# A change to a kernel

A Trainium2 kernel in Tile. Each change is traced through the code before it is run; then its result is given, and at the end why.

## The inputs

From the reference program:

~~~python
D_MODEL = 1024
BATCH = 1
SEQ = 512
DEPTH = 1
RET_HEADS = 4
RET_DK = 128
RET_DV = 128
RET_CHUNK = 128
ROPE_BASE = 10000.0
ATT_Q_HEADS = 8
ATT_KV_HEADS = 2
ATT_GROUP = ATT_Q_HEADS // ATT_KV_HEADS
ATT_HEAD_DIM = 64
WINDOW = 128
ATT_BLOCK = 128
NUM_BUCKETS = 32
MAX_DISTANCE = 128
N_EXPERTS = 32
TOP_K = 4
D_FF = D_MODEL
SWIGLU_ALPHA = 1.702
SWIGLU_LIMIT = 7.0
MOE_BLOCK = 128
PLE_DIM = 256
EPS = 1e-5
RET_WIDTH = RET_HEADS * RET_DV
ATT_WIDTH = ATT_Q_HEADS * ATT_HEAD_DIM
MIX_WIDTH = RET_WIDTH + ATT_WIDTH
IN_SIZES = (RET_HEADS * RET_DK, RET_HEADS * RET_DK, RET_HEADS * RET_DV, RET_WIDTH,
            ATT_Q_HEADS * ATT_HEAD_DIM, ATT_KV_HEADS * ATT_HEAD_DIM, ATT_KV_HEADS * ATT_HEAD_DIM)
IN_WIDTH = sum(IN_SIZES)
kernel_name = "hymba_retention_swa_sinks_moe_ple"
_drawn_inputs = setup_inputs
def setup_inputs(seed: int = 0) -> dict:
    key = jax.random.key(seed)
    ks = jax.random.split(key, 24)
    def nrm(k, shape, scale):
        return jax.random.normal(k, shape, jnp.float32) * scale
    return {
        "x": nrm(ks[0], (BATCH, SEQ, D_MODEL), 1.0),
        "p": nrm(ks[1], (DEPTH, BATCH, SEQ, PLE_DIM), 1.0),
        "positions": (jnp.arange(SEQ, dtype=jnp.int32)[None, :]
                      + jax.random.randint(ks[2], (BATCH, 1), 0, 1024, jnp.int32)),
        "rel_bias_table": nrm(ks[3], (NUM_BUCKETS, ATT_Q_HEADS), 0.5),
        "g_mix_norm": 1.0 + nrm(ks[4], (DEPTH, D_MODEL), 0.01),
        "w_in": nrm(ks[5], (DEPTH, D_MODEL, IN_WIDTH), D_MODEL ** -0.5),
        "b_in": nrm(ks[6], (DEPTH, IN_WIDTH), 0.01),
        "ret_norm_g": 1.0 + nrm(ks[7], (DEPTH, RET_HEADS, RET_DV), 0.01),
        "att_sinks": nrm(ks[8], (DEPTH, ATT_Q_HEADS), 0.5),
        "w_out": nrm(ks[9], (DEPTH, MIX_WIDTH, D_MODEL), MIX_WIDTH ** -0.5),
        "g_moe_norm": 1.0 + nrm(ks[10], (DEPTH, D_MODEL), 0.01),
        "w_router": nrm(ks[11], (DEPTH, D_MODEL, N_EXPERTS), D_MODEL ** -0.5),
        "b_router": nrm(ks[12], (DEPTH, N_EXPERTS), 0.01),
        "w_up": nrm(ks[13], (DEPTH, N_EXPERTS, D_MODEL, 2 * D_FF), D_MODEL ** -0.5),
        "b_up": nrm(ks[14], (DEPTH, N_EXPERTS, 2 * D_FF), 0.01),
        "w_down": nrm(ks[15], (DEPTH, N_EXPERTS, D_FF, D_MODEL), D_FF ** -0.5),
        "b_down": nrm(ks[16], (DEPTH, N_EXPERTS, D_MODEL), 0.01),
        "w_ple_gate": nrm(ks[17], (DEPTH, D_MODEL, D_MODEL), D_MODEL ** -0.5),
        "w_ple_proj": nrm(ks[18], (DEPTH, PLE_DIM, D_MODEL), PLE_DIM ** -0.5),
        "g_ple_norm": 1.0 + nrm(ks[19], (DEPTH, D_MODEL), 0.01),
        "g_final": 1.0 + nrm(ks[20], (D_MODEL,), 0.01),
    }
def setup_inputs(seed=0):
    import zlib
    import numpy as np
    out = dict(_drawn_inputs(seed))
    spreads = {}
    factors = {'ret_norm_g': 17.658,
     'att_sinks': 200.0,
     'b_router': 9.798,
     'b_up': 28.083,
     'b_down': 116.868,
     'g_ple_norm': 200.0,
     'g_final': 200.0,
     'g_mix_norm': 3.163,
     'b_in': 3.503,
     'g_moe_norm': 15.839}
    for name, (base, spread) in spreads.items():
        noise = np.random.default_rng([zlib.crc32(name.encode()), seed]).standard_normal(out[name].shape)
        drawn = base * np.exp(spread * noise) if base else spread * noise
        out[name] = __import__('jax').numpy.asarray(drawn.astype(out[name].dtype))
    for name, factor in factors.items():
        out[name] = (out[name] * factor).astype(out[name].dtype)
    return out
~~~

## The kernel

This version passes the check below. Parts that the changes do not touch are left out, as marked.

~~~python
import math
from contextlib import ExitStack, nullcontext
from types import SimpleNamespace
import numpy as np
import concourse.bass as bass
import concourse.tile as tile
from concourse import bass_utils, mybir
from concourse._compat import with_exitstack
F32 = mybir.dt.float32
F32R = mybir.dt.float32r
BF16 = mybir.dt.bfloat16
I32 = mybir.dt.int32
# ... lines 13 to 15 left out
AX = mybir.AxisListType
PSUM = bass.MemoryType.PSUM
DRAM = bass.MemoryType.DRAM
P = 128
S = 512
NT = S // P
D = 1024
KD = D // P
E = 32
FF = 1024
HR = 4
NEG = -1.0e30
EPS = 1e-5
ALPHA = 1.702
LIMIT = 7.0
S_MAX = float(ALPHA * LIMIT / (1.0 + math.exp(-ALPHA * LIMIT)))
CAP = 96
RAW1, RAW2, RAW3 = 3, 5, 4
# ... lines 34 to 40 stand in the diff
CAPS = 64
def _constants():
    c = np.zeros((P, C_N), np.float64)
    r = np.arange(P)
    c[:, C_ID:C_ID + P] = np.eye(P)
    c[:, C_CAUS:C_CAUS + P] = r[:, None] <= r[None, :]
    c[:, C_IOTA:C_IOTA + P] = r[None, :] - FAR
    c[:, C_TRI:C_TRI + P] = r[:, None] < r[None, :]
    for j in range(383):
        dist = 255 - j
        if 0 <= dist < 128:
            if dist < 16:
                b = dist
            else:
                nf = np.float32(dist)
                b = 16 + int(np.float32(np.log(np.float32(nf / np.float32(16)))) / np.float32(math.log(8.0)) * np.float32(16))
                b = min(b, 31)
            c[b, C_REV + j] = 1.0
        else:
            c[32, C_REV + j] = NEG
    half = np.arange(64, dtype=np.float32)
    c[:, C_INV:C_INV + 64] = (np.float64(10000.0) ** (-(half / np.float32(64)).astype(np.float64)))[None, :]
    t = (np.arange(NT)[None, :, None] * P + r[:, None, None] + 1).astype(np.float64)
    g = 1.0 - 2.0 ** (-5.0 - np.arange(HR))
    c[:, C_KS:C_KS + 16] = (g[None, None, :] ** (-t) * 128.0 ** -0.5).reshape(P, 16)
    c[:, C_OS:C_OS + 16] = (g[None, None, :] ** t).reshape(P, 16)
    c[:, C_SGN] = np.where(r % 64 < 32, 1.0, -1.0)
    c[:, C_IO32:C_IO32 + E] = np.arange(E)[None, :]
    c[:, C_SEL:C_SEL + E] = np.tile(np.eye(E), (4, 1))
    for i in range(NT):
        c[:, C_VB + 2 * i] = i * P - 512
# ... lines 72 to 84 stand in the diff
                 att_sinks, w_out, g_moe_norm, w_router, b_router, w_up, b_up, w_down, b_down,
                 w_ple_gate, w_ple_proj, g_ple_norm, g_final, consts, out):
    nc = tc.nc
    x, p = x[0], p[0, 0]
    w_in, w_out, w_router = w_in[0], w_out[0], w_router[0]
    w_up, w_down, b_up, b_down = w_up[0], w_down[0], b_up[0], b_down[0]
    w_ple_gate, w_ple_proj = w_ple_gate[0], w_ple_proj[0]
    x_v = x.rearrange("(i p) d -> p i d", p=P)
    dram = ctx.enter_context(tc.tile_pool(name="dram", bufs=1, space=DRAM))
# ... lines 94 to 99 stand in the diff
        kw = {}
        if space is not None:
            kw["space"] = space
        if side is not None:
            kw["side"] = side
        return stack.enter_context(tc.tile_pool(name=name, bufs=bufs, reuse_waits="tile", **kw))
    const = pool(ctx, "const")
    rawp = pool(ctx, "rawp", RAW1)
    whp = pool(ctx, "whp", 3)
    wlp = pool(ctx, "wlp", 3)
    small = pool(ctx, "small", 3)
    cst = const.tile([P, C_REV], F32, name="cst")
    nc.scalar.dma_start(out=cst[:, 0:P], in_=consts[:, 0:P])
    ident = cst[:, C_ID:C_ID + P]
    R = SimpleNamespace(eid={})
# ... lines 115 to 118 left out
    def split(raw, parts=None, dst=None):
# ... lines 120 to 126 left out
        for src, to in parts:
            R.split_act = nc.scalar.activation(to(wh), src(raw), AF.Copy)
            R.split_dve = nc.vector.tensor_tensor(out=to(wl), in0=src(raw), in1=to(wh).bitcast(F32), op=ALU.subtract)
# ... lines 130 to 136 left out
        nc.sync.dma_start(out=t.rearrange("p (k c) -> p k c", k=8),
                          in_=w_in[:, 2560:2816].rearrange("(k p) c -> p k c", p=P))
    def w_ret(h, k0):
        def load(t):
            tv = t.rearrange("p (k s c) -> p k s c", k=4, s=4)
            src = w_in[k0 * P:(k0 + 4) * P, :].rearrange("(k p) c -> p k c", p=P)
            for s in range(4):
                c0 = s * 512 + h * P
                nc.sync.dma_start(out=tv[:, :, s, :], in_=src[:, :, c0:c0 + P])
        return load
    def expert_of(w, t):
# ... lines 148 to 154 stand in the diff
            nc.sync.dma_start(out=t, in_=expert_of(w_up, e)[k * P:(k + 1) * P, :])
        return load
    def w_down_piece(e, f):
        def load(t):
            nc.sync.dma_start(out=t.rearrange("p (k c) -> p k c", k=2),
                              in_=expert_of(w_down, e)[f * 2 * P:(f + 1) * 2 * P, :].rearrange("(k p) c -> p k c", p=P))
        return load
    def w_proj_piece(t):
        nc.sync.dma_start(out=t.rearrange("p (k c) -> p k c", k=2),
                          in_=w_ple_proj.rearrange("(k p) c -> p k c", p=P))
# ... lines 165 to 181 left out
    def prefetch(after=None):
        if free and state["next"] < min(len(pieces), state["limit"]):
            t, pl_ = raw_tile()
            if after is not None:
                nc.scalar.activation(t[:, 0:1], after[:, 0:1], AF.Copy)
# ... lines 187 to 201 left out
    def bcast(pl_, src, n, name, eng=None, bufs=1):
        t = pl_.tile([P, n], F32, name=name, bufs=bufs)
        (eng or nc.gpsimd).dma_start(out=t, in_=src.rearrange("(o n) -> o n", o=1).broadcast_to([P, n]))
        return t
    def rstd(ss, n, width, mul=None, table=False):
        v = small.tile([P, width], F32, name=f"rs_v{width}")
        y = small.tile([P, width], F32, name=f"rs_y{width}")
        t = small.tile([P, width], F32, name=f"rs_t{width}")
# ... lines 210 to 216 left out
        else:
            nc.vector.tensor_scalar(y.bitcast(I32), v.bitcast(I32), -0.5, float(0x5f3759df), op0=ALU.mult, op1=ALU.add)
# ... lines 219 to 227 left out
        if not table:
            vyy()
            w = small.tile([P, width], F32, name=f"rs_w{width}")
# ... lines 231 to 236 left out
    def sumsq(src, junk):
        ss = small.tile([P, 1], F32, name="ss")
        nc.scalar.activation(junk, src, AF.Square, accum_out=ss)
        return ss
    def split_ps(t, hi, lo):
        nc.scalar.activation(hi, t, AF.Copy)
        return nc.vector.tensor_tensor(out=lo, in0=t, in1=hi.bitcast(F32), op=ALU.subtract)
    def split_t(tp, src, hi, lo, n=KD):
        for g in range(0, n, 4):
            m = min(4, n - g)
            t = tp.tile([P, 4, P], F32, name="tp")
            for j in range(m):
                nc.tensor.transpose(out=t[:, j, :], in_=src[:, (g + j) * P:(g + j + 1) * P], identity=ident)
            ins = split_ps(t[:, 0:m, :], hi[:, g:g + m, :], lo[:, g:g + m, :])
        return ins
    def mm3(o, lhs, rhs, first, last):
# ... lines 253 to 255 left out
        nc.tensor.matmul(o, lhsT=ah, rhs=bl, start=False, stop=last)
    def mm4(o, lhs, rhs, first, last):
        for a, b in ((0, 0), (1, 0), (0, 1)):
            for k in range(4):
                nc.tensor.matmul(o, lhsT=lhs(k)[a], rhs=rhs(k)[b], start=(first and (a, b, k) == (0, 0, 0)),
                                 stop=(last and (a, b, k) == (0, 1, 3)))
# ... lines 262 to 270 left out
    tp = pool(px, "tpp", 2, PSUM)
# ... lines 272 to 278 left out
    bias_c = const.tile([P, 16], F32, name="bias_c")
    pos_i = const.tile([P, NT], I32, name="pos_i")
# ... lines 281 to 290 left out
    warm = small.tile([P, 1], F32, name="warm", bufs=1)
    nc.vector.memset(warm, 1.0)
    nc.scalar.activation(warm, warm, AF.Sqrt)
    nc.scalar.dma_start(out=cst[:, P:C_REV], in_=consts[:, P:C_REV])
    nc.gpsimd.dma_start(out=pos_i, in_=positions[0].rearrange("(i p) -> p i", p=P))
    sink_b = bcast(const, att_sinks[0], 8, "sink_b")
    for i in range(NT):
# ... lines 298 to 300 left out
        split_t(tp, xn, xh[:, :, i * P:(i + 1) * P], xl[:, :, i * P:(i + 1) * P])
# ... lines 302 to 315 left out
    nc.gpsimd.dma_start(out=rng_b, in_=ret_norm_g.rearrange("o h d -> o (h d)").broadcast_to([P, 512]))
    def side_tables():
        rev_c = at2.tile([P, 512], F32, name="s_sb")[:, 0:384]
        nc.scalar.dma_start(out=rev_c, in_=consts[:, C_REV:C_N])
        tab = at2.tile([P, 512], F32, name="pT")[:, 0:P]
        nc.vector.memset(tab, 0.0)
        nc.vector.memset(tab[32:33, :], 1.0)
        tab8 = small.tile([32, 8, 1], F32, name="tab8", bufs=1)
        nc.gpsimd.dma_start(out=tab8, in_=rel_bias_table.rearrange("b (h o) -> b h o", o=1))
        nc.vector.tensor_copy(out=tab[0:32, :].rearrange("p (h r) -> p h r", r=16), in_=tab8.broadcast_to([32, 8, 16]))
# ... lines 326 to 331 left out
        t = tp.tile([P, 4, P], F32, name="tp")
        nc.tensor.transpose(out=t[:, 0, :], in_=vec, identity=ident)
        nc.vector.tensor_copy(out=bias_c, in_=t[:, 0, 0:16])
        t = tp.tile([P, 4, P], F32, name="tp")
        nc.tensor.matmul(t[:, 0:3, :], lhsT=tab, rhs=rev_c, start=True, stop=True)
        rev = at2.tile([P, 512], F32, name="s_sb")[:, 0:384]
        nc.vector.tensor_copy(out=rev, in_=flat(t[:, 0:3, :]))
        nc.gpsimd.dma_start(out=rev_d, in_=rev.rearrange("p (o j) -> p o j", o=1).broadcast_to([P, 8, 384]))
        nc.gpsimd.dma_start(out=band, in_=bass.AP(tensor=rev_d.tensor, offset=rev_d.offset + 127,
                                                  ap=[[383, P], [P * 384, 8], [1, 256]]))
    def attention_in():
# ... lines 343 to 350 left out
        t = tp.tile([P, 4, P], F32, name="tp")
        for i in range(NT):
            nc.tensor.transpose(out=t[:, i, :], in_=avT[:, i * P:(i + 1) * P], identity=ident)
# ... lines 354 to 366 left out
    def rotary_tables():
        pos_f = small.tile([P, NT], F32, name="pos_f", bufs=1)
        nc.vector.tensor_copy(out=pos_f, in_=pos_i)
        ang = rp.tile([P, 2, 256], F32, name="qkT").rearrange("p a b -> p (a b)")[:, 0:256].rearrange("p (i d) -> p i d", i=NT)
        for i in range(NT):
            nc.vector.tensor_scalar(ang[:, i, :], cst[:, C_INV:C_INV + 64], pos_f[:, i:i + 1], None, op0=ALU.mult)
# ... lines 373 to 377 left out
        for dst, shift in ((sin, 0.0), (cos, 0.25)):
# ... lines 379 to 392 left out
            with tc.issue_after(R.sqrt.ins):
                nc.scalar.activation(dst, red, AF.Sin)
        nc.vector.tensor_scalar(nsin, sin, -1.0, None, op0=ALU.mult)
    def attention(nb):
# ... lines 397 to 399 left out
        for kv in range(2):
            rows = slice(kv * 64, kv * 64 + 64)
            o_ps = oap.tile([P, 4, P], F32, name="o_ps")
            sm = small.tile([P, 4], F32, name="sm")
            mx = small.tile([P, 4], F32, name="mx")
            nmx = small.tile([P, 4], F32, name="nmx")
            for gp in range(2):
                h0 = kv * 4 + gp * 2
                g2 = slice(gp * 2, gp * 2 + 2)
                s_ps = sps.tile([P, 512], F32, name="s_ps").rearrange("p (a b) -> p a b", a=2)
                for g in range(2):
                    nc.tensor.matmul(s_ps[:, g, 0:nk * P], lhsT=aqT[rows, gp * 2 + g, nb * P:(nb + 1) * P],
                                     rhs=akT[rows, k0:k0 + nk * P], start=True, stop=True)
# ... lines 413 to 416 left out
                nc.vector.tensor_reduce(out=mx[:, g2], in_=s_sb[:, :, 0:nk * P], op=ALU.max, axis=AX.X)
                nc.vector.tensor_tensor(out=mx[:, g2], in0=mx[:, g2], in1=sink_b[:, h0:h0 + 2], op=ALU.max)
                nc.vector.tensor_scalar(nmx[:, g2], mx[:, g2], -1.0, None, op0=ALU.mult)
                for g in range(2):
                    c = gp * 2 + g
                    nc.scalar.activation(s_sb[:, g, 0:nk * P], s_sb[:, g, 0:nk * P], AF.Exp, bias=nmx[:, c:c + 1],
                                         accum_out=sm[:, c:c + 1])
                t = tp.tile([P, 4, P], F32, name="tp")
                for g in range(2):
                    for kb in range(nk):
                        nc.tensor.transpose(out=t[:, g * nk + kb, :], in_=s_sb[:, g, kb * P:(kb + 1) * P], identity=ident)
                pT = at2.tile([P, 512], F32, name="pT").rearrange("p (a b) -> p a b", a=4)
                nc.any.tensor_copy(out=pT[:, 0:2 * nk], in_=t[:, 0:2 * nk])
                for g in range(2):
                    for kb in range(nk):
                        nc.tensor.matmul(o_ps[:, gp * 2 + g, 0:64], lhsT=pT[:, g * nk + kb, :],
                                         rhs=av[:, k0 // P + kb, rows], start=(kb == 0), stop=(kb == nk - 1))
            es = small.tile([P, 4], F32, name="es")
            nc.vector.tensor_tensor(out=es, in0=sink_b[:, kv * 4:kv * 4 + 4], in1=mx, op=ALU.subtract)
            nc.scalar.activation(es, es, AF.Exp)
            nc.vector.tensor_tensor(out=es, in0=es, in1=sm, op=ALU.add)
            nc.vector.reciprocal(out=es, in_=es)
            nc.vector.tensor_tensor(
                out=o_sb[:, kv * 256:(kv + 1) * 256].rearrange("p (g d) -> p g d", g=4),
                in0=o_ps[:, :, 0:64], in1=es.rearrange("p (g o) -> p g o", o=1).broadcast_to([P, 4, 64]), op=ALU.mult)
        split_t(tp, o_sb, mix[nb][0][:, 4:8, :], mix[nb][1][:, 4:8, :], n=4)
    caus = cst[:, C_CAUS:C_CAUS + P]
    ks = cst[:, C_KS:C_KS + 16].rearrange("p (i h) -> p i h", h=HR)
    osc = cst[:, C_OS:C_OS + 16].rearrange("p (i h) -> p i h", h=HR)
    b_v = b_in[0:1, 0:2048].rearrange("o (s c) -> o s c", s=4)
    def retention(h):
        bias = rp.tile([P, 4, P], F32, name="bias", bufs=1)
        nc.gpsimd.dma_start(out=bias, in_=b_v[:, :, h * P:(h + 1) * P].broadcast_to([P, 4, P]))
# ... lines 450 to 452 left out
        for grp in range(2):
            i0 = grp * 2
            u = rp.tile([P, 2, 512], F32, name="u")
            for ii in range(2):
                tok = slice((i0 + ii) * P, (i0 + ii + 1) * P)
# ... lines 458 to 466 left out
            i2 = slice(i0, i0 + 2)
            for t_o, t_i, tab_ in ((0, 1, nsin), (1, 0, sin)):
                nc.gpsimd.tensor_tensor(
                    out=rbv[:, :, :, t_o, :], in0=uv[:, :, :, t_i, :],
                    in1=tab_[:, i2].rearrange("p i (o d) -> p i o d", o=1).broadcast_to([P, 2, 2, 64]), op=ALU.mult)
            nc.vector.tensor_tensor(
                out=ra.rearrange("p i (a d) -> p i a d", a=4), in0=u[:, :, 0:256].rearrange("p i (a d) -> p i a d", a=4),
                in1=cos[:, i2].rearrange("p i (o d) -> p i o d", o=1).broadcast_to([P, 2, 4, 64]), op=ALU.mult)
            nc.vector.tensor_tensor(out=ra, in0=ra, in1=rb, op=ALU.add)
            t = tp.tile([P, 4, P], F32, name="tp")
            for a in range(2):
                for ii in range(2):
                    nc.tensor.transpose(out=t[:, a * 2 + ii, :], in_=ra[:, ii, a * P:(a + 1) * P], identity=ident)
            qkT = rp.tile([P, 2, 256], F32, name="qkT")
            nc.scalar.activation(flat(qkT), flat(t), AF.Copy)
            vs = rp.tile([P, 2, P], F32, name="vs")
            nc.gpsimd.tensor_tensor(out=vs, in0=u[:, :, 256:384], in1=ks[:, i2, h:h + 1].broadcast_to([P, 2, P]),
# ... lines 484 to 486 left out
            nc.gpsimd.tensor_tensor(
                out=gt, in0=gt, in1=rng_b[:, h * P:(h + 1) * P].rearrange("p (o d) -> p o d", o=1).broadcast_to([P, 2, P]),
                op=ALU.mult)
            o_ps = orp.tile([P, 4, P], F32, name="or_ps")
            for ii in range(2):
                n = i0 + ii
                cs = slice(ii * P, (ii + 1) * P)
# ... lines 494 to 509 left out
            ss = small.tile([P, 2], F32, name="ss2")
            for ii in range(2):
                junk = rp.tile([P, P], F32, name="junk", bufs=1)
                nc.scalar.activation(junk, o_ps[:, ii, :], AF.Square, scale=osc[:, i0 + ii, h:h + 1],
# ... lines 514 to 516 left out
            nc.vector.tensor_tensor(out=y, in0=o_ps[:, 0:2, :], in1=rs.rearrange("p (i o) -> p i o", o=1).broadcast_to([P, 2, P]),
                                    op=ALU.mult)
            nc.vector.tensor_tensor(out=y, in0=y, in1=gt, op=ALU.mult)
            t = tp.tile([P, 4, P], F32, name="tp")
            for ii in range(2):
                nc.tensor.transpose(out=t[:, ii, :], in_=y[:, ii, :], identity=ident)
# ... lines 523 to 537 left out
    rt = pool(right, "rt", side="right")
# ... lines 539 to 544 left out
    R.bias = rt.tile([P, 1536], F32R, name="bias")
    sv = b_raw[:, 0:1024].rearrange("p (c t) -> p c t", t=2)[:, :, 1]
    nc.gpsimd.tensor_scalar(sv, sv, 1.0, None, op0=ALU.add)
    b_hi = whp.tile([P, 2048], F32R, name="wh")
    nc.scalar.activation(b_hi[:, 0:1536], b_raw[:, 0:1536], AF.Copy)
    for r0 in (0, 64):
        nc.gpsimd.memset(b_raw[r0:r0 + E, 0:1536], 0.0)
    nc.vector.scalar_tensor_tensor(R.bias, in0=b_hi[:, 0:1536].bitcast(F32), scalar=cst[:, C_SGN:C_SGN + 1],
                                   in1=b_raw[:, 0:1536], op0=ALU.mult, op1=ALU.add)
    state["limit"] = n_moe
    while free:
        prefetch()
    free.append(b_pool)
    prefetch()
# ... lines 559 to 569 stand in the diff
    nc.gpsimd.memset(same, 0.0)
    for v in range(2):
        nc.gpsimd.memset(same[v * 64:v * 64 + 64, v * 64:v * 64 + 64], 1.0)
# ... lines 573 to 588 stand in the diff
        eng.tensor_copy(out=v[..., 4], in_=r0)
        eng.tensor_tensor(out=r1, in0=r0, in1=v[..., 4], op=ALU.subtract)
        eng.tensor_copy(out=v[..., 5], in_=r1)
    tl = pool(px, "tl", 2, side="right")
    h1 = tl.tile([P, NT, D], F32, name="h1", bufs=1)
    for i in range(NT):
        nc.gpsimd.dma_start(out=h1[:, i, :], in_=x_v[:, i, :])
    g_moe = xe[1]
    nc.gpsimd.dma_start(out=g_moe, in_=g_moe_norm[0].rearrange("(o n) -> o n", o=1).broadcast_to([P, D]))
    b_rt = bcast(tl, b_router[0], E, "b_rt")
    wr = tl.tile([P, KD, E], F32, name="wr", bufs=1)
    nc.gpsimd.dma_start(out=wr, in_=w_router.rearrange("(k p) e -> p k e", p=P))
# ... lines 601 to 607 stand in the diff
        top_f = small.tile([P, 4], F32, name="top_f")
        nv = small.tile([P, 1], F32, name="nv")
        gk = small.tile([P, 4], F32, name="gk")
        gs = small.tile([P, 1], F32, name="gs")
# ... lines 612 to 618 stand in the diff
        nc.vector.tensor_reduce(out=msk, in_=oh.rearrange("p k e -> p e k"), op=ALU.add, axis=AX.X)
        nc.vector.tensor_copy(out=msk_b[:, i, :], in_=msk)
        nc.gpsimd.tensor_scalar(nv, top_v[:, 0:1], -1.0, None, op0=ALU.mult)
# ... lines 622 to 627 stand in the diff
            nc.tensor.matmul(o, lhsT=ones_b, rhs=msk_b[:, j, :], start=(j == 0), stop=False)
        nc.tensor.matmul(o, lhsT=tri_b, rhs=msk_b[:, i, :], start=(i == 0), stop=True)
        nc.vector.scalar_tensor_tensor(posm[:, i, :], in0=msk, scalar=-FAR, in1=o, op0=ALU.mult, op1=ALU.add)
        nc.vector.tensor_scalar(v_all[:, i, 0:2, 2], o[:, 0:2], -1.0, None, op0=ALU.mult)
        og = tl.tile([P, 4, E], F32, name="og", bufs=1)
        nc.gpsimd.tensor_tensor(out=og, in0=oh, in1=gk.rearrange("p (k o) -> p k o", o=1).broadcast_to([P, 4, E]), op=ALU.mult)
        nc.vector.tensor_reduce(out=gates[:, i, :], in_=og.rearrange("p k e -> p e k"), op=ALU.add, axis=AX.X)
        fill_v(v_all[:, i, 0:2], None, gates[:, i, 0:2], tl.tile([P, 2], F32, name="r0"), tl.tile([P, 2], F32, name="r1"),
               nc.gpsimd)
    lg = tl.tile([P, NT, E], F32, name="lg", bufs=1)
    hs = [[None, None] for _ in range(NT)]
    for c in range(2):
        cs = slice(c * 512, (c + 1) * 512)
        ws = {1: next_piece(), 0: next_piece()}
        for i in range(NT):
            tok = slice(i * P, (i + 1) * P)
# ... lines 644 to 652 left out
            t = tp.tile([P, 4, P], F32, name="tp")
            for j in range(4):
                k = c * 4 + j
                nc.tensor.transpose(out=t[:, j, :], in_=h1[:, i, k * P:(k + 1) * P], identity=ident)
            hs[i][c] = small.tile([P, 1], F32, name="hs", bufs=8)
            ht = tl.tile([P, 4, P], F32, name="hT")
            nc.scalar.activation(flat(ht), h1[:, i, cs], AF.Square, scale=1.0 / 32.0, accum_out=hs[i][c])
            nc.scalar.activation(ht, t, AF.Copy)
# ... lines 661 to 665 left out
            else:
                nc.vector.tensor_tensor(out=lg[:, i, :], in0=o, in1=lg[:, i, :], op=ALU.add)
                xn = tl.tile([P, D], F32, name="xn")
                for cc in range(2):
                    cs = slice(cc * 512, (cc + 1) * 512)
                    nc.gpsimd.tensor_tensor(out=xn[:, cs], in0=h1[:, i, cs], in1=g_moe[:, cs], op=ALU.mult)
                r = rstd(hs[i], None, 1)
                R.last_act = nc.scalar.activation(xn, xn, AF.Copy, scale=r)
                logits = tl.tile([P, E], F32, name="logits")
                nc.vector.scalar_tensor_tensor(logits, in0=lg[:, i, :], scalar=r, in1=b_rt, op0=ALU.mult, op1=ALU.add)
# ... lines 676 to 706 stand in the diff
                                     in_=xg.rearrange("s (h d) -> (s h) d", h=h),
                                     in_offset=bass.IndirectOffsetOnAxis(ap=idx[0:n, :], axis=0),
                                     bounds_check=S * h - 1, oob_is_err=False)
    def prep(src):
        h, l = R.sa.tile([P, KD, P], F32R, name="xTh", bufs=1), R.sa.tile([P, KD, P], F32R, name="xTl", bufs=1)
        R.prep = split_t(R.tp, src, h, l)
        return h, l
    def transposed64(src, dst, scale=1.0):
        t = R.tp.tile([P, 4, P], F32, name="tp")
        for j in range(4):
            nc.tensor.transpose(out=t[:, j, :], in_=src[:, j * P:(j + 1) * P], identity=ident)
        nc.scalar.activation(dst.rearrange("p (v j) s -> p j v s", v=2), t.rearrange("p j (v s) -> p j v s", v=2), AF.Copy,
                             scale=scale)
        return dst
    def prep64(src):
        h = R.sa.tile([P, KD, P], F32R, name="xTh", bufs=1).bitcast(F32)[:, 0:4, :]
        return transposed64(src, h.rearrange("p j (v s) -> p (j v) s", v=2))
    def act_t64(a):
        return transposed64(a, R.sb.tile([P, KD, 64], F32, name="aT64", bufs=1), 1.0 / ALPHA)
    def add_bias(o, e, c0, n, **kw):
# ... lines 727 to 733 stand in the diff
    def up(xT, piece, e):
        h = [up_tile(), up_tile()]
        for k in range(KD):
            wh, wl = piece(k)
            for a, w in ((xT[0], wh), (xT[1], wh), (xT[0], wl)):
                for n in range(4):
                    nc.tensor.matmul(h[n // 2][:, n % 2 * 512:n % 2 * 512 + 512], lhsT=a[:, k, :],
                                     rhs=w[:, n * 512:(n + 1) * 512], start=(k == 0 and a is xT[0] and w is wh), stop=False)
        add_bias(h, e, 0, 1024, start=False, stop=True)
# ... lines 743 to 749 stand in the diff
        n = w.shape[1] // 2
        for c in range(0, n, 512):
            for v in range(2):
                nc.tensor.matmul(o[v * 64:v * 64 + 64, c:c + 512], lhsT=xT[:, k, :], rhs=w[:, v * n + c:v * n + c + 512],
                                 start=False, stop=last, tile_position=(0, v * 64))
    def up64(xT, e):
        h = up_tile()
        bias64(h, e, 0)
        for k in range(KD):
            whole_piece(lambda w: pairs64(h, xT, k, w, k == KD - 1))
# ... lines 760 to 769 left out
    def act(h):
        sg = R.sb.tile([P, FF], F32, name="sg", bufs=1)
        a = R.sb.tile([P, FF], F32, name="a", bufs=1)
        for v, h_ in enumerate(h):
            hv = h_.rearrange("p (c t) -> p c t", t=2)
            cs = slice(v * 512, (v + 1) * 512)
            nc.scalar.activation(sg[:, cs], hv[:, :, 0], AF.Silu, scale=ALPHA)
# ... lines 777 to 782 left out
    def act_t(a, dst=None):
        h, l = dst or [R.sb.tile([P, KD, P], F32R, name=n, bufs=1) for n in ("aTh", "aTl")]
        for g in range(2):
            t = R.tp.tile([P, 4, P], F32, name="tp")
            for j in range(4):
                k = g * 4 + j
                nc.tensor.transpose(out=t[:, j, :], in_=a[:, k * P:(k + 1) * P], identity=ident)
            g4 = slice(g * 4, g * 4 + 4)
            nc.scalar.activation(h[:, g4, :], t, AF.Copy, scale=1.0 / ALPHA)
# ... lines 792 to 805 left out
                                         start=False, stop=(k == KD - 1 and w is wl))
        return o
    def gated(o, gate):
        y = R.sb.tile([P, D], F32, name="y")
        nc.scalar.activation(y[:, 0:o.shape[1]], o, AF.Copy, scale=gate)
        return y
    def scatter(y, idx, n, h=1):
        nc.gpsimd.indirect_dma_start(out=acc.rearrange("s (h d) -> (s h) d", h=h),
                                     out_offset=bass.IndirectOffsetOnAxis(ap=idx[0:n, :], axis=0),
                                     in_=y[0:n, 0:D // h], in_offset=None, bounds_check=S * h - 1, oob_is_err=False,
# ... lines 816 to 826 stand in the diff
        nc.tensor.matmul(o, lhsT=ones_b, rhs=msk_b[:, j, :], start=(j == 0), stop=(j == NT - 1))
    key = tl.tile([P, E], F32, name="key", bufs=1)
    nc.vector.scalar_tensor_tensor(key, in0=o, scalar=float(E), in1=cst[:, C_KEY:C_KEY + E], op0=ALU.mult, op1=ALU.add)
    cmp = tl.tile([P, E], F32, name="cmp", bufs=1)
# ... lines 831 to 850 stand in the diff
    nb_f = tl.tile([P, NT, E], F32, name="nb_f", bufs=1)
    for j in range(NT):
        nc.vector.tensor_scalar(nb_f[:, j, :], more, float(j * P), None, op0=ALU.is_gt)
    nb_s = tl.tile([P, E], F32, name="msk")
    nc.vector.tensor_reduce(out=nb_s, in_=nb_f.rearrange("p j e -> p e j"), op=ALU.add, axis=AX.X)
    nc.vector.tensor_copy(out=nblk, in_=nb_s)
    nb_m = small.tile([P, 1], F32, name="nb_m", bufs=1)
# ... lines 858 to 880 stand in the diff
        R.sb = pool(stack, f"{tag}_sb", 2)
        R.up = pool(stack, f"{tag}_up", 2, PSUM)
        if dn:
            R.dn = pool(stack, f"{tag}_dn", 1, PSUM)
        R.tp = pool(stack, f"{tag}_tp", 2, PSUM)
    mx = ctx.enter_context(ExitStack())
    open_pools(mx, "moe")
    with tc.issue_after(R.last.ins), tc.issue_after(R.last_act.ins):
        ahead = [next_piece() for _ in range(2)]
        with tc.issue_after(R.split_dve.ins):
            xT = prep(xe[0])
        nc.scalar.activation(warm, warm, AF.Silu)
    with tc.issue_after(R.prep.ins):
        ahead.append(next_piece())
    aT = None
    for e in range(E + 1):
        if e < E:
            def piece(k, e=e):
                if ahead:
# ... lines 900 to 912 stand in the diff
        if e == E:
            tmp = raw_tile()
            p_sb = tmp[0][:, 0:D].rearrange("p (i d) -> p i d", i=NT)
            nc.sync.dma_start(out=p_sb, in_=p.rearrange("(i p) d -> p i d", p=P))
            state["limit"] = n_moe + 3
            for _ in range(3):
                prefetch(after=y)
            ph, pl = halves(raw_tile(F32R)[0], 2)
            for i in range(NT):
                split_t(R.tp, p_sb[:, i, :], ph[:, :, i * P:(i + 1) * P], pl[:, :, i * P:(i + 1) * P], n=2)
            aT = aT_last
        if e > 0:
            big = BIG[e - 1]
            y = gated(down(aT, lambda f: next_piece(), e - 1) if big else down64(aT, e - 1), routes[e - 1][1])
            scatter(y, routes[e - 1][0], CAP if big else P, 1 if big else 2)
        if e < E - 1:
            aT = act_t(a) if BIG[e] else act_t64(a)
# ... lines 930 to 933 left out
    def project(ps, js):
        for j in js:
            for c in range(2):
                tok = slice(j * P, (j + 1) * P)
# ... lines 938 to 940 left out
        for j in js:
            nc.scalar.activation(proj[j], ps[:, (j - js[0]) * D:(j - js[0] + 1) * D], AF.Copy)
    project(R.dn.tile([P, D], F32, name="dn"), (0,))
# ... lines 944 to 948 left out
    any_v = nc.values_load(any_blk[0:1, 0:1], min_val=0, max_val=NT)
    with tc.If(any_v > 0), ExitStack() as sx:
        open_pools(sx, "ovf", False)
        ov = pool(sx, "ovf")
        nc.vector.tensor_tensor(out=posm, in0=posm, in1=cap_r.rearrange("p (o e) -> p o e", o=1).broadcast_to([P, NT, E]),
                                op=ALU.subtract)
        for i in range(NT):
            nc.gpsimd.dma_start(out=pos_d.rearrange("e p i -> p e i")[:, :, i], in_=posm[:, i, :])
            nc.gpsimd.dma_start(out=gate_d.rearrange("e p i -> p e i")[:, :, i], in_=gates[:, i, :])
        pe = ov.tile([P, NT], F32, name="pe")
        ge = ov.tile([P, NT], F32, name="ge")
        with tc.For_i(0, E, 1) as ev:
            n_e = nc.values_load(nblk[0:1, bass.ds(ev, 1)], min_val=0, max_val=NT)
            nc.sync.dma_start(out=pe, in_=pos_d[bass.ds(ev, 1), :, :].rearrange("o p i -> p (o i)"))
            nc.sync.dma_start(out=ge, in_=gate_d[bass.ds(ev, 1), :, :].rearrange("o p i -> p (o i)"))
            nc.vector.tensor_scalar(pe, pe, float(P), None, op0=ALU.add)
            with tc.For_i(0, n_e, 1):
                nc.vector.tensor_scalar(pe, pe, -float(P), None, op0=ALU.add)
                v = ov.tile([P, NT, 6], BF16, name="v")
                for c in range(2):
                    nc.vector.tensor_copy(out=v[:, :, c], in_=vb[:, :, c])
                nc.vector.tensor_scalar(v[:, :, 2], pe, -1.0, -FAR, op0=ALU.mult, op1=ALU.add)
                fill_v(v, None, ge, ov.tile([P, NT], F32, name="r0"), ov.tile([P, NT], F32, name="r1"), nc.vector)
                idx, gate = route(pe.rearrange("p (i o) -> p i o", o=1), v)
                xd = R.sb.tile([P, D], F32, name="y")
                nc.gpsimd.memset(xd, 0.0)
                gather(idx, xd, P)
                xTd = prep(xd)
                def product(o, lhs, w, b, plus, c0=0):
                    for n in range(o.shape[1] // 512):
                        os = slice(n * 512, (n + 1) * 512)
                        cs = slice(c0 + n * 512, c0 + (n + 1) * 512)
                        for k in range(KD):
                            t = t_f[:, 0:512]
                            nc.sync.dma_start(out=t, in_=w[bass.ds(ev, 1), k * P:(k + 1) * P, cs].rearrange("o p c -> p (o c)"))
# ... lines 984 to 986 left out
                        nc.sync.dma_start(out=bt, in_=b[bass.ds(ev, 1), cs].broadcast_to([P, 512]))
# ... lines 988 to 997 left out
                scatter(gated(od, gate), idx, P)
    ep2 = pool(ctx, "ep2", 2)
    mm = pool(ctx, "mm_e", 1, PSUM)
    tp = pool(ctx, "tp_e", 2, PSUM)
    for i in range(NT):
        ld = nc.sync.dma_start(out=h2[i], in_=acc[i * P:(i + 1) * P, :])
    with tc.issue_after(ld.ins):
# ... lines 1005 to 1009 left out
    free += [t[1] for t in (last, tmp, tf, tr)]
    hT = {}
    ss1 = {}
    def transposed(i):
        hT[i] = ep2.tile([P, KD, P], F32R, name="hh"), ep2.tile([P, KD, P], F32R, name="hl")
        split_t(tp, h2[i], *hT[i])
    def gate(i, c, parts=1):
        n = 512 // parts
        for j in range(parts):
            cs = slice(c * 512 + j * n, c * 512 + (j + 1) * n)
# ... lines 1020 to 1024 left out
            with tc.issue_after(R.split_act.ins):
                nc.scalar.activation(sig, ps, AF.Sigmoid)
            nc.vector.tensor_tensor(out=proj[i][:, cs], in0=proj[i][:, cs], in1=sig, op=ALU.mult)
            ss = small.tile([P, 1], F32, name="ss_e", bufs=8)
            nc.scalar.activation(sig, proj[i][:, cs], AF.Square, scale=1.0 / 32.0, accum_out=ss)
            nc.gpsimd.tensor_tensor(out=proj[i][:, cs], in0=proj[i][:, cs], in1=g_ple[:, cs], op=ALU.mult)
            ss1.setdefault(i, []).append(ss)
    def finish(i):
# ... lines 1033 to 1038 left out
        for c in range(2):
            cs = slice(c * 512, (c + 1) * 512)
            ss.append(small.tile([P, 1], F32, name="ss_f", bufs=4))
            nc.vector.scalar_tensor_tensor(h2[i][:, cs], in0=proj[i][:, cs], scalar=r, in1=h2[i][:, cs], op0=ALU.mult,
                                           op1=ALU.add)
            nc.scalar.activation(proj[i][:, cs], h2[i][:, cs], AF.Square, scale=1.0 / 32.0, accum_out=ss[c])
            nc.gpsimd.tensor_tensor(out=h2[i][:, cs], in0=h2[i][:, cs], in1=g_fin[:, cs], op=ALU.mult)
        r = rstd(ss, None, 1)
        for c in range(2):
            cs = slice(c * 512, (c + 1) * 512)
            o = ep2.tile([P, 512], F32, name="o", bufs=4)
            if c == 0:
                nc.scalar.activation(o, h2[i][:, cs], AF.Copy, scale=r)
# ... lines 1052 to 1092 left out
~~~

## The check

Each version is built for the chip and then run in the instruction-level simulator with its race detector on. The run must end, and the outputs must be finite and agree with the reference within bounds. A version can fail by a data race, a semaphore race, a deadlock, NaN or inf, wrong values, a read of memory that it has not written, or a refusal by the build. The simulator fills memory that was never written with NaN and refuses most reads of bytes that still belong to an earlier tile. Tile gives a tile its slot at its first write; tiles of one tag take their slots in the order in which the code first writes them, while other ready work may be reordered; a deadlock over slots is found when the kernel is built.

## Change 1, to the kernel above

~~~diff
--- before.py
+++ after.py
@@ -34,7 +34,7 @@
 FAR = 1000.0
 C_ID, C_CAUS, C_IOTA, C_TRI = 0, 128, 256, 384
 C_INV, C_KS, C_OS, C_IO32, C_SEL, C_VB, C_BASE = 512, 576, 592, 608, 640, 672, 680
-C_BASE2, C_SGN, C_HALF, C_EID, C_KEY, C_RANK, C_REV, C_N = 688, 696, 697, 698, 704, 736, 768, 1152
+C_SGN, C_HALF, C_EID, C_TOK, C_KEY, C_REV, C_N = 696, 697, 698, 700, 704, 736, 1120
 BIG = [c == "L" for c in "LL" + "SLLSL" * 5 + "SLLLS"]
 NBIG = sum(BIG)
 RANK = [sum(BIG[:t]) if BIG[t] else NBIG + t - sum(BIG[:t]) for t in range(len(BIG))]
@@ -72,13 +72,11 @@
         c[:, C_VB + 2 * i + 1] = r
     c[:, C_BASE] = 512
     c[:, C_BASE + 1] = r
-    c[:, C_BASE2] = 512
-    c[:, C_BASE2 + 1] = r % 64
     c[:, C_HALF] = r // 64
     c[:, C_EID] = (r % E) / 4
     c[:, C_KEY:C_KEY + E] = -np.arange(E)[None, :]
     c[:, C_KEY:C_KEY + 2] += np.array([[65536, 32768]])
-    c[:, C_RANK:C_RANK + E] = np.array(RANK)[None, :]
+    c[:, C_TOK:C_TOK + NT] = np.arange(NT)[None, :] * P + r[:, None] - 512
     return c.astype(np.float32)
 @with_exitstack
 def hymba_kernel(ctx, tc, x, p, positions, rel_bias_table, g_mix_norm, w_in, b_in, ret_norm_g,
@@ -94,6 +92,7 @@
     acc = dram.tile([S, D], F32, name="acc")
     xg = dram.tile([S, D], F32, name="xg")
     rev_d = dram.tile([P, 8, 384], F32, name="rev_d")
+    slot_d = [dram.tile([CAP * E, 2], F32, name=f"slot_d{k}") for k in range(4)]
     pos_d = dram.tile([E, P, NT], F32, name="pos_d")
     gate_d = dram.tile([E, P, NT], F32, name="gate_d")
     def pool(stack, name, bufs=1, space=None, side=None):
@@ -148,7 +147,8 @@
         if t < 2:
             return w[t]
         if t not in R.eid:
-            R.eid[t] = nc.values_load(R.eid_i[0:1, t:t + 1], engines=[mybir.EngineType.SP], min_val=0, max_val=E - 1)
+            r = RANK[t]
+            R.eid[t] = nc.values_load(R.eid_i[0:1, r:r + 1], engines=[mybir.EngineType.SP], min_val=0, max_val=E - 1)
         return w[bass.ds(R.eid[t], 1)].rearrange("o k c -> (o k) c")
     def w_up_piece(e, k):
         def load(t):
@@ -559,11 +559,11 @@
     ident_b = const.tile([P, P], BF16, name="ident_b")
     tri_b = const.tile([P, P], BF16, name="tri_b")
     ones_b = const.tile([P, P], BF16, name="ones_b")
-    base_b = const.tile([P, 16], BF16, name="base_b")
+    base_b = const.tile([P, 6], BF16, name="base_b")
     nc.gpsimd.tensor_copy(out=ident_b, in_=ident)
     nc.gpsimd.tensor_copy(out=tri_b, in_=cst[:, C_TRI:C_TRI + P])
     nc.gpsimd.memset(ones_b, 1.0)
-    nc.gpsimd.tensor_copy(out=base_b, in_=cst[:, C_BASE:C_BASE + 16])
+    nc.gpsimd.tensor_copy(out=base_b, in_=cst[:, C_BASE:C_BASE + 6])
     sel = const.tile([P, E], F32R, name="sel")
     nc.scalar.activation(sel[:, 0:2], cst[:, C_SEL:C_SEL + 2], AF.Copy)
     same = const.tile([P, P], F32, name="same")
@@ -573,16 +573,20 @@
     iota = cst[:, C_IOTA:C_IOTA + P]
     io32 = cst[:, C_IO32:C_IO32 + E]
     vb = cst[:, C_VB:C_VB + 8].rearrange("p (i c) -> p i c", c=2)
-    pg = rt.tile([P, NT, 2 * E], F32, name="pg")
-    posm, gates = pg[:, :, 0:E], pg[:, :, E:2 * E]
-    posp = rt.tile([P, NT, E], F32, name="posp")
+    posm = rt.tile([P, NT, E], F32, name="posm")
+    gates = rt.tile([P, NT, E], F32, name="gates")
     cap_r = rt.tile([P, E], F32, name="cap_r")
     R.eid_i = rt.tile([P, E], I32, name="eid_i")
     msk_b = rt.tile([P, NT, E], BF16, name="msk_b")
-    v_all = rt.tile([P, NT, E, 6], BF16, name="v_all")
+    v_all = rt.tile([P, NT, 2, 6], BF16, name="v_all")
+    pay = rt.tile([P, NT, 4, 2], F32, name="pay")
+    slots = rt.tile([P, E, 2], F32, name="slots")
+    slot_i = rt.tile([P, E], I32, name="slot_i")
     nblk = rt.tile([P, E], I32, name="nblk")
     xe = [rt.tile([P, D], F32, name=f"xe{j}") for j in range(2)]
     nc.gpsimd.memset(xe[0], 0.0)
+    for k in range(4):
+        nc.gpsimd.dma_start(out=slot_d[k].rearrange("(s e) c -> s (e c)", e=E), in_=xe[0][0:CAP, 0:2 * E])
     def fill_v(v, pos_neg, gate, r0, r1, eng):
         eng.tensor_copy(out=v[..., 3], in_=gate)
         eng.tensor_tensor(out=r0, in0=gate, in1=v[..., 3], op=ALU.subtract)
@@ -601,7 +605,10 @@
     nc.gpsimd.tensor_tensor(out=wr, in0=wr, in1=bias_c[:, 6:14].rearrange("p (k o) -> p k o", o=1).broadcast_to([P, KD, E]),
                             op=ALU.mult)
     for c in range(2):
-        nc.gpsimd.tensor_copy(out=v_all[:, :, :, c], in_=vb[:, :, c:c + 1].broadcast_to([P, NT, E]))
+        nc.gpsimd.tensor_copy(out=v_all[:, :, :, c], in_=vb[:, :, c:c + 1].broadcast_to([P, NT, 2]))
+    oh_all = tl.tile([P, NT, 4, E], F32, name="oh_all", bufs=1)
+    for k in range(4):
+        nc.gpsimd.tensor_copy(out=pay[:, :, k, 0], in_=cst[:, C_TOK:C_TOK + NT])
     def route_tile(i, logits):
         top_v = small.tile([P, 8], F32, name="top_v")
         top_i = small.tile([P, 8], U32, name="top_i")
@@ -612,7 +619,7 @@
         nc.vector.max(out=top_v, in_=logits)
         nc.vector.max_index(out=top_i, in_max=top_v, in_values=logits)
         nc.vector.tensor_copy(out=top_f, in_=top_i[:, 0:4])
-        oh = tl.tile([P, 4, E], F32, name="oh")
+        oh = oh_all[:, i]
         nc.vector.tensor_tensor(out=oh, in0=io32.rearrange("p (o e) -> p o e", o=1).broadcast_to([P, 4, E]),
                                 in1=top_f.rearrange("p (k o) -> p k o", o=1).broadcast_to([P, 4, E]), op=ALU.is_equal)
         msk = tl.tile([P, E], F32, name="msk")
@@ -622,6 +629,7 @@
         nc.scalar.activation(gk, top_v[:, 0:4], AF.Exp, bias=nv, accum_out=gs)
         nc.vector.reciprocal(out=gs, in_=gs)
         nc.vector.tensor_scalar(gk, gk, gs, None, op0=ALU.mult)
+        nc.gpsimd.tensor_copy(out=pay[:, i, :, 1], in_=gk)
         t = tp.tile([P, 4, P], F32, name="tp")
         o = t[:, 0, 0:E]
         for j in range(i):
@@ -676,31 +684,21 @@
                 nc.sync.dma_start(out=xg[tok, :], in_=xn)
                 nc.sync.dma_start(out=acc[tok, :], in_=h1[:, i, :])
                 route_tile(i, logits)
-    def route(posm_ap, v_ap, big=True):
+    def route(posm_ap, v_ap):
         sm = R.sa.tile([P, NT, P], BF16, name="slot_m")
-        if big:
-            nc.vector.tensor_tensor(out=sm, in0=iota.rearrange("p (o s) -> p o s", o=1).broadcast_to([P, NT, P]),
-                                    in1=posm_ap.broadcast_to([P, NT, P]), op=ALU.is_equal)
-        else:
-            nc.vector.tensor_tensor(out=sm.rearrange("p i (u s) -> p i u s", u=2),
-                                    in0=iota[:, 0:64].rearrange("p (o u s) -> p o u s", o=1, u=1).broadcast_to([P, NT, 2, 64]),
-                                    in1=posm_ap.rearrange("p i (o u) -> p i o u", o=1).broadcast_to([P, NT, 2, 64]),
-                                    op=ALU.is_equal)
-        b0 = 0 if big else C_BASE2 - C_BASE
+        nc.vector.tensor_tensor(out=sm, in0=iota.rearrange("p (o s) -> p o s", o=1).broadcast_to([P, NT, P]),
+                                in1=posm_ap.broadcast_to([P, NT, P]), op=ALU.is_equal)
         t = R.tp.tile([P, 4, P], F32, name="tp")
-        idx = small.tile([P, 1], I32, name="idx", bufs=8)
-        ig = small.tile([P, 2], F32, name="ig", bufs=8)
+        idx = small.tile([P, 1], I32, name="idx", bufs=4)
+        ig = small.tile([P, 2], F32, name="ig", bufs=4)
         for c in range(2):
             o = t[:, 0, c * 3:c * 3 + 3]
-            nc.tensor.matmul(o, lhsT=ident_b, rhs=base_b[:, b0 + c * 3:b0 + c * 3 + 3], start=True, stop=False)
+            nc.tensor.matmul(o, lhsT=ident_b, rhs=base_b[:, c * 3:c * 3 + 3], start=True, stop=False)
             for i in range(NT):
                 nc.tensor.matmul(o, lhsT=sm[:, i, :], rhs=v_ap[:, i, c * 3:c * 3 + 3], start=False, stop=(i == NT - 1))
             nc.vector.tensor_reduce(out=ig[:, c:c + 1], in_=o, op=ALU.add, axis=AX.X)
             if c == 0:
-                if big:
-                    R.last = nc.vector.tensor_copy(out=idx, in_=ig[:, 0:1])
-                else:
-                    nc.vector.tensor_scalar(idx, ig[:, 0:1], 2.0, cst[:, C_HALF:C_HALF + 1], op0=ALU.mult, op1=ALU.add)
+                R.last = nc.vector.tensor_copy(out=idx, in_=ig[:, 0:1])
         return idx, ig[:, 1:2]
     def gather(idx, dst, n, h=1):
         return nc.gpsimd.indirect_dma_start(out=dst[0:n, 0:D // h], out_offset=None,
@@ -727,7 +725,7 @@
         for c in range(0, n, 512):
             for v in range(2):
                 rows = slice(v * 64, v * 64 + 64)
-                nc.tensor.matmul(o[v][:, c:c + 512], lhsT=sel[rows, e:e + 1].broadcast_to([64, P]),
+                nc.tensor.matmul(o[v][:, c:c + 512], lhsT=sel[rows, RANK[e]:RANK[e] + 1].broadcast_to([64, P]),
                                  rhs=R.bias[rows, c0 + c:c0 + c + 512], **kw)
     def up_tile():
         return R.up.tile([P, 1024], F32, name="up")
@@ -743,7 +741,7 @@
         return h
     def bias64(o, e, c0):
         s2 = R.sa.tile([P, P], F32R, name="sel2")
-        nc.scalar.activation(s2, same, AF.Copy, scale=sel[:, e:e + 1].bitcast(F32))
+        nc.scalar.activation(s2, same, AF.Copy, scale=sel[:, RANK[e]:RANK[e] + 1].bitcast(F32))
         for c in range(0, o.shape[1], 512):
             nc.tensor.matmul(o[:, c:c + 512], lhsT=s2, rhs=R.bias[:, c0 + c:c0 + c + 512], start=True, stop=False)
     def pairs64(o, xT, k, w, last):
@@ -816,11 +814,15 @@
                                      compute_op=ALU.add)
     R.sa, R.sb, R.tp = tl, tl, tp
     routes = {}
-    def static_route(e):
-        routes[e] = route((posm if e < 2 else posp)[:, :, e:e + 1], v_all[:, :, e, :], BIG[e])
+    def static_gather(e):
+        if e < 2:
+            routes[e] = route(posm[:, :, e:e + 1], v_all[:, :, e, :])
+        else:
+            r = RANK[e]
+            routes[e] = slot_i[:, r:r + 1], slots[:, r, 1:2]
         R.last_pool = gather(routes[e][0], xe[e % 2], CAP if BIG[e] else P, 1 if BIG[e] else 2)
-    static_route(0)
-    static_route(1)
+    static_gather(0)
+    static_gather(1)
     t = tp.tile([P, 4, P], F32, name="tp")
     o = t[:, 0, 0:E]
     for j in range(NT):
@@ -831,20 +833,35 @@
     kc = small.tile([P, 2], F32, name="kc", bufs=1)
     nc.vector.tensor_tensor(out=cmp, in0=key, in1=cst[:, C_SEL:C_SEL + E], op=ALU.mult)
     nc.vector.tensor_reduce(out=kc[:, 0:1], in_=cmp, op=ALU.add, axis=AX.X)
+    lt = tl.tile([P, E], BF16, name="lt", bufs=1)
+    nc.vector.tensor_scalar(lt, key, kc[:, 0:1], None, op0=ALU.is_lt)
+    rank4 = t[:, 2, 0:E]
+    nc.tensor.matmul(rank4, lhsT=ones_b, rhs=lt, start=True, stop=True)
     nc.vector.tensor_scalar(cmp, key, kc[:, 0:1], None, op0=ALU.is_gt)
     nc.vector.tensor_reduce(out=kc[:, 1:2], in_=cmp, op=ALU.add, axis=AX.X)
-    perm = rt.tile([P, 2 * E], F32, name="perm")
-    nc.gpsimd.memset(perm, 0.0)
-    nc.vector.tensor_scalar(perm[:, 0:E], cst[:, C_RANK:C_RANK + E], kc[:, 1:2], None, op0=ALU.is_equal)
+    perm = tl.tile([P, E], F32, name="perm", bufs=1)
+    nc.vector.tensor_scalar(perm, io32, kc[:, 1:2], None, op0=ALU.is_equal)
     u = t[:, 1, 0:E]
-    nc.tensor.matmul(u, lhsT=cst[:, C_EID:C_EID + 1].broadcast_to([P, P]), rhs=perm[:, 0:E], start=True, stop=True)
+    nc.tensor.matmul(u, lhsT=cst[:, C_EID:C_EID + 1].broadcast_to([P, P]), rhs=perm, start=True, stop=True)
+    base_r = tl.tile([P, 1, E], F32, name="base_r", bufs=1)
+    nc.vector.tensor_scalar(base_r[:, 0, :], rank4, 0.25, FAR * E, op0=ALU.mult, op1=ALU.add)
+    val = tl.tile([P, NT, E], F32, name="val", bufs=1)
+    nc.vector.scalar_tensor_tensor(val, in0=posm, scalar=float(E), in1=base_r.broadcast_to([P, NT, E]), op0=ALU.mult,
+                                   op1=ALU.add)
+    nc.vector.tensor_tensor(out=oh_all, in0=oh_all, in1=val.rearrange("p i (k e) -> p i k e", k=1).broadcast_to([P, NT, 4, E]),
+                            op=ALU.mult)
+    dest_f = small.tile([P, NT * 4], F32, name="dest_f", bufs=1)
+    nc.vector.tensor_reduce(out=dest_f, in_=oh_all.rearrange("p i k e -> p (i k) e"), op=ALU.add, axis=AX.X)
+    dest = small.tile([P, NT * 4], I32, name="dest", bufs=1)
+    nc.vector.tensor_copy(out=dest, in_=dest_f)
+    for i in range(NT):
+        for k in range(4):
+            nc.gpsimd.indirect_dma_start(
+                out=slot_d[k], out_offset=bass.IndirectOffsetOnAxis(ap=dest[:, i * 4 + k:i * 4 + k + 1], axis=0),
+                in_=pay[:, i, k, :], in_offset=None, bounds_check=CAP * E - 1, oob_is_err=False)
     nc.vector.tensor_copy(out=R.eid_i, in_=u)
     R.order = nc.scalar.activation(sel[:, 2:E], perm[:, 2:E], AF.Copy)
-    lt = tl.tile([P, E], BF16, name="lt", bufs=1)
-    nc.vector.tensor_scalar(lt, key, kc[:, 0:1], None, op0=ALU.is_lt)
-    u = t[:, 2, 0:E]
-    nc.tensor.matmul(u, lhsT=ones_b, rhs=lt, start=True, stop=True)
-    nc.vector.tensor_scalar(cap_r, u, 4.0 * NBIG - 2.0, None, op0=ALU.is_lt)
+    nc.vector.tensor_scalar(cap_r, rank4, 4.0 * NBIG - 2.0, None, op0=ALU.is_lt)
     nc.vector.tensor_scalar(cap_r, cap_r, float(CAP - CAPS), float(CAPS), op0=ALU.mult, op1=ALU.add)
     more = tl.tile([P, E], F32, name="cmp", bufs=1)
     nc.vector.tensor_tensor(out=more, in0=o, in1=cap_r, op=ALU.subtract)
@@ -858,23 +875,16 @@
     nc.vector.tensor_reduce(out=nb_m, in_=nb_s, op=ALU.max, axis=AX.X)
     any_blk = rt.tile([P, 1], I32, name="any_blk")
     nc.vector.tensor_copy(out=any_blk, in_=nb_m)
-    nc.vector.tensor_copy(out=perm[E:2 * E, E:2 * E], in_=perm[E:2 * E, 0:E])
-    nc.vector.memset(perm[E:2 * E, 0:E], 0.0)
-    t = tp.tile([P, 4, P], F32, name="tp")
-    for i in range(NT):
-        nc.tensor.transpose(out=t[0:2 * E, i, :], in_=pg[:, i, :], identity=ident)
-    pgT = tl.tile([2 * E, NT, P], F32, name="pgT", bufs=1)
-    nc.scalar.activation(pgT, t[0:2 * E], AF.Copy)
-    t = tp.tile([P, 4, P], F32, name="tp")
-    for i in range(NT):
-        nc.tensor.matmul(t[:, i, 0:2 * E], lhsT=pgT[:, i, :], rhs=perm[0:2 * E, :], start=True, stop=True)
-    nc.vector.tensor_copy(out=posp, in_=t[:, :, 0:E])
-    gp = tl.tile([P, NT, E], F32, name="gp", bufs=1)
-    nc.scalar.activation(gp, t[:, :, E:2 * E], AF.Copy)
-    ts_ = slice(2, E)
-    nc.gpsimd.tensor_scalar(v_all[:, :, ts_, 2], posp[:, :, ts_], -1.0, -FAR, op0=ALU.mult, op1=ALU.add)
-    fill_v(v_all[:, :, ts_], None, gp[:, :, ts_], tl.tile([P, NT, E - 2], F32, name="s0", bufs=1),
-           tl.tile([P, NT, E - 2], F32, name="s1", bufs=1), nc.gpsimd)
+    tab = tl.tile([P, 4, 2 * E], F32, name="tab", bufs=1)
+    for k in range(4):
+        nc.gpsimd.dma_start(out=tab[0:CAP, k, :], in_=slot_d[k].rearrange("(s e) c -> s (e c)", e=E))
+    R.slots = nc.vector.tensor_reduce(out=slots.rearrange("p e c -> p (e c)")[0:CAP], in_=tab[0:CAP].rearrange("p k f -> p f k"),
+                                      op=ALU.add, axis=AX.X)
+    nc.gpsimd.dma_start(out=slots[64:P, NBIG:E, :], in_=slots[0:64, NBIG:E, :])
+    nc.vector.tensor_scalar(slot_i[0:CAP, 0:NBIG], slots[0:CAP, 0:NBIG, 0], 512.0, None, op0=ALU.add)
+    half = tl.tile([P, E], F32, name="cmp", bufs=1)[:, NBIG:E]
+    nc.vector.tensor_scalar(half, slots[:, NBIG:E, 0], 2.0, 1024.0, op0=ALU.mult, op1=ALU.add)
+    nc.vector.tensor_scalar(slot_i[:, NBIG:E], half, cst[:, C_HALF:C_HALF + 1], None, op0=ALU.add)
     px.close()
     def open_pools(stack, tag, dn=True):
         R.sa = pool(stack, f"{tag}_sa", 2)
@@ -900,13 +910,12 @@
                     return ahead.pop(0)
                 with tc.issue_after(R.act.ins) if (e, k) == (1, 2) else nullcontext():
                     return next_piece()
+            if e + 2 < E:
+                static_gather(e + 2)
             h = up(xT, piece, e) if BIG[e] else up64(xT, e)
             a = act(h)
             if e + 1 < E:
                 xT = (prep if BIG[e + 1] else prep64)(xe[(e + 1) % 2])
-            if e + 2 < E:
-                with tc.issue_after(R.split_dve.ins):
-                    static_route(e + 2)
         if e == E - 1:
             last = raw_tile()
             aT_last = act_t64(a)
~~~

### Trace

1. Hunks in diff order.
- Constants: C_BASE2 and C_RANK go, C_TOK = 700 arrives, C_REV = 736, C_N = 1120.
- `_constants`: C_TOK column i holds i*128 + r − 512.
- New DRAM tiles `slot_d[k]`, [3072, 2] fp32, four of them.
- `expert_of`: reads `R.eid_i` at RANK[t].
- `base_b` shrinks to 6 columns.
- rt pool: `posm` and `gates` become separate tiles, `v_all` is [P,4,2,6], `pay`, `slots`, `slot_i` are new; four DMAs zero `slot_d` from `xe[0]`.
- `oh_all` [P,4,4,32] in `tl`; `pay[...,0]` takes the token value.
- `route_tile`: `oh` is a slice of `oh_all`; `pay[...,1]` takes `gk`.
- `route`: the small branch goes; `idx` and `ig` drop to 4 bufs.
- `add_bias`, `bias64`: `sel` column RANK[e].
- `static_gather`: experts 2 and up use `slot_i` and `slots`.
- Ranking: `perm` by rank, `rank4`, `val`, `dest`, 16 indirect scatters.
- The permutation matmuls give way to a read-back of `slot_d`.
- Expert loop: the gather for e+2 moves ahead of `up`.

2. Constants. Columns 700..703 lie between C_EID = 698 and C_KEY = 704. C_N − C_REV = 384 matches `rev_c` of width 384. `base_b` copies columns 680..685, with values 512, r, 0, 0, 0, 0, and `route` reads 0:3 and 3:6. All lie inside the tile.

3. Rank indexing. `kc[:,1]` counts keys greater than that of expert p%32, which is its rank. `perm[p,j]` is 1 where j equals that rank. `u[:,j]` sums (r%32)/4 over four copies, giving the expert id at rank j, so `eid_i` is indexed by rank, as `r = RANK[t]` expects. BIG has 2+25+5 = 32 entries and NBIG = 2+15+3 = 20. RANK[0]=0, RANK[1]=1, RANK[2]=20, RANK[3]=2, RANK[31]=31. Is `sel` written at every column read? Columns 0:2 come from C_SEL, 2:32 from `perm[:, 2:E]`, and RANK[e] ≥ 2 for e ≥ 2. Experts 0 and 1 hold ranks 0 and 1: the offsets 65536 and 32768 exceed count*32 ≤ 16384 and differ by more than that.

4. PSUM tile `t`. It is one bank: `o` at columns 0:32, `u` at 128:160, `rank4` at 256:288. The Trainium skill, page "PSUM — Partial Sum Buffer", states that a starting matmul clears written-bits over the bank, not data. The `o` group has closed before `rank4` starts, since `lt` depends on `key`, and `rank4` and `u` are single matmuls. The later reads of `o` in `more` and of `rank4` in `cap_r` find their data. Each new VectorE instruction has at most one PSUM input, and Tile serializes same-bank accesses of two engines within the tile.

5. Destinations. For a chosen expert `posm` = pos − 1000. `rank4` counts smaller keys over 128 partitions, 4*rank. `val` = (pos−1000)*32 + rank + 32000 = pos*32 + rank, exact in fp32. Example: pos 5, rank 20 gives row 180, which the view "(s e) c" reads as s=5, e=20. Pos 95, rank 31 gives 3071, the bound; pos ≥ 96 gives ≥ 3072 and is dropped by `bounds_check` with `oob_is_err=False`. Does one DMA repeat an index? The page "DMA: Bandwidth & Descriptors" warns of that. The pair (pos, rank) is unique for each token and expert, so no row repeats within or across scatters. `oh_all[:, i]` is fully written by each `route_tile` before the in-place multiply. The definition of U32 and the line that forms `gs` do not matter here.

6. Order on `slot_d[k]`. The zero DMA covers 96 × 64 values = 3072 × 2, the whole tile, read from `xe[0]` after its memset and before `static_gather(0)` overwrites it. Four scatters follow per k, then the read into `tab[0:96,k]`. These DMAs share a queue, which does not order them; the order comes from Tile's dependencies on the pool tile, named in every access. `g_moe = xe[1]` is untouched by the zeroing.

7. Slot tables. The reduce writes `slots[0:96]`, all columns; each row has at most one non-zero k. An empty slot gives 0, so the big index is 512, past the bound 511, and is skipped. Token 0 gives −512+512 = 0. The DMA copies partitions 0:64 onto 64:128 for ranks 20..31, disjoint from its source, and overwrites small positions 64..95, which `cap_r` = 64 hands to the overflow path. The small index is 2*(tok−512)+1024+half = 2*tok+half; empty gives 1024 or 1025, past 1023. `half` reads `slots[:, 20:32, 0]`, written on all 128 partitions. Its tag "cmp" has one slot; `more` is last read by the `nb_f` lines, which depend on nothing later, so the slot frees.

8. Coverage of big ranks. `slot_i[0:96, 0:20]` is written, and `gather` and `scatter` read `idx[0:n]` with n = 96. The gate differs. `routes[e][1]` is `slots[:, r, 1:2]`, all 128 partitions, and `gated` runs `nc.scalar.activation(y[:, 0:o.shape[1]], o, AF.Copy, scale=gate)` over 128 partitions. Who writes `slots[96:128, 0:20]`? The reduce stops at partition 95, the DMA covers only `NBIG:E`, and no memset of `slots` is printed; the tile is new in this diff, so any writer would stand in it. Previously `ig` was written on all 128 partitions. Trip e=3 gates expert 2 with rank 20, fully written. Trip e=4 gates expert 3 with rank 2 and reads `slots[96:128, 2, 1]`, 32 unwritten words. The same recurs for all 18 big experts from 3 to 30. `rt` opens in mid-kernel on the right side; whether those bytes held an earlier tile depends on lines left out. Either way the read is of bytes that `slots` never wrote. Rows 96..127 of `y` are never scattered, so a tolerated NaN would stay out of the output.

9. Moved gather. At trip e, `static_gather(e+2)` writes `xe[e%2]`. Its previous contents were read by `prep` in trip e−1, or before the loop for e=0. Trip 0 writes `xe[0]` with expert 2, then `prep(xe[1])` reads expert 1; trip 1 writes `xe[1]`, then `prep64(xe[0])` reads expert 2. Trip 29 gathers expert 31, read in trip 30. The write-after-read edge comes from Tile. The dropped `issue_after(R.split_dve.ins)` was an ordering hint without data. Small gathers leave stale finite rows in empty slots, whose gate is 0 and whose index is out of bounds.

10. Pools. `idx` and `ig` have two users before the overflow loop, within 4 bufs. `slots` and `slot_i` live in `rt`, whose stack is `right`, not `px`. Space: `oh_all` 2 KiB, `tab` 1 KiB, `val` 0.5 KiB arrive; `pgT`, `gp`, `s0`, `s1`, `posp` and most of `v_all` leave. New VectorE operands start at partition 0. GpSimd copies touch SBUF only.

11. Weighing. Indices, ranks, PSUM use and DMA order close. One fault stands on every schedule: the per-partition scale read of `slots[96:128, r, 1]` for big ranks, first at trip e=4. It cannot corrupt the output, so the version passes only if the simulator lets that read through. The forecast is a stop on a read of unwritten or stale memory, with NaN in `y` on the way as the second possibility.

Verdict before the run: it reads memory that it has not written, or goes out of bounds (chance of passing: 17 in 100).

### Result

The version read memory that it had not written, or went out of bounds.

~~~text
RuntimeError: Attempt to read data for sbuf tensor slots_2051 (id: 333) accessed memory that's potentially conflicting with
  - aqT_275 (line 314, id: 55)
~~~

## Trying a fix

Step 8 found it: the reduce fills `slots` only on partitions 0 to 95, and `gated` scales 128 partitions with `slots[:, r, 1:2]`, first for expert 3, rank 2. The refused bytes of `slots` on partitions 96 to 127 still belong to `aqT`. A write of those 20 big-rank columns is needed.

~~~diff
--- before.py
+++ after.py
@@ -881,4 +881,5 @@
     R.slots = nc.vector.tensor_reduce(out=slots.rearrange("p e c -> p (e c)")[0:CAP], in_=tab[0:CAP].rearrange("p k f -> p f k"),
                                       op=ALU.add, axis=AX.X)
+    nc.vector.memset(slots[CAP:P, 0:NBIG, :], 0.0)
     nc.gpsimd.dma_start(out=slots[64:P, NBIG:E, :], in_=slots[0:64, NBIG:E, :])
     nc.vector.tensor_scalar(slot_i[0:CAP, 0:NBIG], slots[0:CAP, 0:NBIG, 0], 512.0, None, op0=ALU.add)
~~~

The memset covers partitions 96 to 127 of ranks 0 to 19; the reduce and the copy cover the rest, so each gate column is written on 128 partitions. The memset overlaps neither and takes no space. Rows 96 to 127 of `y` become zero and are not scattered. `slot_i` is read only to partition 95 for big ranks. The remaining risk is a wrong value or race after trip 4 that the stop hid, which weighs less than the closed fault. Chance of passing: 82 in 100.

The patched version passed the check.

The check passed: the memset gives `slots` the bytes that `gated` reads. The rows that `scatter` sends are the same with and without it, so by the code the patch only quiets the check. It was not run on a chip. "A write of those 20 big-rank columns is needed" is too wide: experts 0 and 1 take their gates from `route`, so 18 columns are read. Placing the refusal on partitions 96 to 127 is inferred; the message names no partitions. Limiting `gated` to the `n` scattered rows is another place to mend, but only with the read of `after[:, 0:1]` in `prefetch(after=y)` limited too, since it spans 128 partitions of expert 30's `y`; untested.

## Why change 1 failed

The rule, from the check and borne out by the message: most reads of bytes still owned by an earlier tile are refused, and here that held although the result is discarded. Before the change `ig[:, 1:2]`, written by `route` on all 128 partitions, protected this scale.

By the code only the checker objects: the scale is per partition, and `scatter` sends `y[0:n]` with n = CAP, so the extra rows do not leave SBUF. On a chip: not run.

The trace in hindsight. Step 8 decided it: it compared the writers of `slots` with the partitions that `gated` spans. Its counts hold: NBIG = 20, RANK[3] = 2, 18 big experts from 3 to 30, 32 words. One phrase of step 5 is false: `rank4` does not count smaller keys. `lt[p, e]` is 1 where the key of expert e is below that of expert p%32, so the sum over partitions counts the larger keys, four times each; the value 4*rank that step 5 used is right, and the slip did not touch the verdict.

Step 8 left open whether the bytes held an earlier tile, which rested on left-out lines; the message settles that they did. It also settles step 11's doubt: the simulator refused the read. Steps 6 and 9 rested on Tile's dependency tracking; the patched version keeps those lines and passed with the race detector on. The trace named no second fault, and the run of the patched version showed none.

To carry over. When a per-partition operand such as `scale=` moves to a new tile filled only up to a capacity (`[0:CAP]`), compare the partitions that each reader spans with those written under that name, for each column range, even where the extra rows are discarded later.
